# A change to a kernel

A Trainium2 kernel in Tile for eight cores. Each change is traced through the code before it is run; then its result is given, and at the end why.

## The inputs

From the reference program:

~~~python
D_MODEL = 2048
BATCH = 1
SEQ = 256
DEPTH = 2
GRID_W = 64
CTX_LEN = 256
EXPAND = 2
D_INNER = EXPAND * D_MODEL
A_WIDTH = D_INNER // 2
H_A = 8
DV_A = A_WIDTH // H_A
DK_A = DV_A // 2
QK_WIDTH = H_A * DK_A
B_WIDTH = D_INNER - A_WIDTH
G_B = 8
GB_DIM = B_WIDTH // G_B
EVEN_IN = 2 * QK_WIDTH + 2 * A_WIDTH + 2 * B_WIDTH
C_WIDTH = D_INNER
ODD_IN = 4 * C_WIDTH
CONV_W = 3
CHUNK = 128
ROPE_BASE = 10000.0
EPS = 1e-6
N_EVEN = (DEPTH + 1) // 2
N_ODD = DEPTH // 2
kernel_name = "hybrid_retnet_fnet_shortconv_prefix_dit"
_drawn_inputs = setup_float32
def setup_float32(seed: int = 0) -> dict:
    key = jax.random.key(0)
    ks = jax.random.split(key, 15)
    def nrm(k, shape, scale):
        return jax.random.normal(k, shape, jnp.float32) * scale
    base = jnp.asarray(np.log(-np.log1p(-2.0 ** (-5.0 - np.arange(H_A)))), jnp.float32)
    return {
        'x': nrm(ks[0], (BATCH, SEQ, D_MODEL), 1.0),
        'c': nrm(ks[1], (BATCH, D_MODEL), 1.0),
        'ctx': nrm(ks[2], (BATCH, CTX_LEN, D_MODEL), 1.0),
        'c_ctx': nrm(ks[3], (D_MODEL,), 1.0),
        'ada_w': nrm(ks[4], (DEPTH, D_MODEL, 3 * D_MODEL), 0.5 * D_MODEL ** -0.5),
        'ada_b': nrm(ks[5], (DEPTH, 3 * D_MODEL), 0.02),
        'norm_w': 1.0 + nrm(ks[6], (DEPTH, D_MODEL), 0.02),
        'ev_w_in': nrm(ks[7], (N_EVEN, D_MODEL, EVEN_IN), D_MODEL ** -0.5),
        'ret_decay_logit': base[None, None, :] + nrm(ks[8], (N_EVEN, 2, H_A), 0.1),
        'fno_w': nrm(ks[9], (N_EVEN, G_B, GB_DIM, GB_DIM), GB_DIM ** -0.5),
        'ev_w_out': nrm(ks[10], (N_EVEN, D_INNER, D_MODEL), D_INNER ** -0.5),
        'od_w_in': nrm(ks[11], (N_ODD, D_MODEL, ODD_IN), D_MODEL ** -0.5),
        'conv_w': nrm(ks[12], (N_ODD, CONV_W, C_WIDTH), CONV_W ** -0.5),
        'od_w_out': nrm(ks[13], (N_ODD, C_WIDTH, D_MODEL), C_WIDTH ** -0.5),
        'final_norm_w': 1.0 + nrm(ks[14], (D_MODEL,), 0.02),
    }
def setup_float32(seed=0):
    import zlib
    import numpy as np
    out = dict(_drawn_inputs(seed))
    spreads = {}
    factors = {'norm_w': 4.967, 'final_norm_w': 2.785}
    for name, (base, spread) in spreads.items():
        noise = np.random.default_rng([zlib.crc32(name.encode()), seed]).standard_normal(out[name].shape)
        drawn = base * np.exp(spread * noise) if base else spread * noise
        out[name] = __import__('jax').numpy.asarray(drawn.astype(out[name].dtype))
    for name, factor in factors.items():
        out[name] = (out[name] * factor).astype(out[name].dtype)
    return out
def setup_inputs():
    return {k: jnp.asarray(v).astype(jnp.bfloat16) for k, v in setup_float32(0).items()}
~~~

## The kernel

This version passes the check below.

~~~python
import numpy as np
import ml_dtypes
import concourse.bass as bass
import concourse.tile as tile
from concourse import mybir
BF = mybir.dt.bfloat16
F32 = mybir.dt.float32
I32 = mybir.dt.int32
ACTF = mybir.ActivationFunctionType
ALU = mybir.AluOpType
AX = ("core_a", "core_b", "hbm")
GROUPS = [list(range(8))]
EPS = 1e-6
WARM = 5
WARM2 = 1
DEPTH = 4
D = 2048
NC = 16
SYNC = mybir.DependencyInfo(mybir.DependencyClass.Sync, mybir.DependencyReason.DATA)
def input_shard_spec():
    return {
        "norm_w": (None, AX),
        "ret_decay_logit": (None, None, AX),
        "fno_w": (None, AX, None, None),
        "conv_w": (None, None, AX),
        "od_w_out": (None, AX, None),
    }
def _consts():
    p = np.arange(128)
    cols = {}
    out = []
    pos = 0
    def add(name, a):
        nonlocal pos
        a = np.asarray(a, np.float32).reshape(128, -1)
        cols[name] = (pos, pos + a.shape[1])
        pos += a.shape[1]
        out.append(a)
    t = np.arange(256)
    inv = 10000.0 ** (-np.arange(32) / 32.0)
    ang = np.concatenate([(t // 64)[:, None] * inv, (t % 64)[:, None] * inv], -1).T
    j = np.arange(2)[None, :] * 128 + p[:, None]
    w = 2 * np.pi * (j[:, :, None] * t[None, None, :] % 256) / 256.0
    add("fh", np.stack([np.cos(w), np.sin(w)], 2)[:, :, :, 0:129])
    add("cos", np.concatenate([np.cos(ang), np.cos(ang)], 0))
    add("sin", np.concatenate([-np.sin(ang), np.sin(ang)], 0))
    return np.concatenate(out, 1).astype(ml_dtypes.bfloat16), cols
def kernel(tc, ins, outs):
    nc = tc.nc
    carr, ccol = _consts()
    cdram = nc.inline_tensor(carr, name="kconst")
    ET = mybir.EngineType
    with tc.sbuf_pool(name="sb", bufs=1) as sb, tc.psum_pool(name="ps", bufs=4) as pp, tc.manual_schedule(
        engines={ET.PE, ET.DVE, ET.Activation, ET.SP, ET.Pool}
    ):
        _body(tc, nc, ins, outs[0], sb, pp, cdram, ccol)
def _body(tc, nc, ins, out, sb, pp, cdram, ccol):
    def T(shape, dt, name, **kw):
        return sb.tile(shape, dt, name=name, **kw)
    def PS(shape=(128, 512), dt=F32):
        return pp.tile(list(shape), dt, name="ps", tag="ps", bufs=4)
    def OP():
        return pp.tile([128, 512], F32, name="op", tag="op", bufs=4)
    def mm(o, lhsT, rhs, start, stop):
        nc.tensor.matmul(o, lhsT, rhs, start=start, stop=stop)
    chain = []
    hold = []
    depths = [6]
    def wl(dst, src):
        depth = depths[0]
        ins_ = nc.sync.dma_start(out=dst, in_=src)
        while hold:
            tc.add_manual_dep(ins_.ins, hold.pop().ins.name, SYNC, reason="exchange first")
        if len(chain) >= depth:
            tc.add_manual_dep(ins_.ins, chain[-depth].ins.name, SYNC, reason="bounded queue")
        chain.append(ins_)
    def load_cols(dst, w, c0, n, pieces=4, mid=None):
        s = w[:, bass.ds(pid * n + c0, n)].rearrange("(k p) n -> p k n", p=128)
        st = NC // pieces
        for i in range(pieces):
            wl(dst[:, i * st : (i + 1) * st, :], s[:, i * st : (i + 1) * st, :])
            if mid and i == 0:
                mid()
    def rms(ss, nm, w=1):
        t = T([128, w], F32, nm)
        u = T([128, w], F32, nm + "e")
        nc.vector.tensor_scalar(u[:], ss, EPS, None, ALU.add)
        nc.gpsimd.tensor_tensor(t[:], u[:], mhalf[:, 0:w], ALU.pow)
        return t
    mhalf = T([128, 2], F32, "mhalf")
    nc.vector.memset(mhalf[:], -0.5)
    wzt = T([128, 3, 512], BF, "wzt", tag="cwr")
    wz = wzt[:, 0, :]
    nc.vector.memset(wz, 0.0)
    epst = T([128, 1], F32, "epst")
    nc.vector.memset(epst[:], EPS)
    holder = {}
    def gather(sem, dst, src, pattern, sizes=None):
        cc = holder["cc"]
        inc = cc.remote_dma_broadcast_einops(dst, src, remote_sem=cc.sems[sem], repeat=pattern, sizes=sizes)
        cc.wait_inc(cc.sems[sem], inc, acquire=[dst])
    def a2a(sem, dst, src, pattern="R (S i) f -> S (R i) f"):
        cc = holder["cc"]
        inc = cc.remote_dma_broadcast_einops(dst, src, remote_sem=cc.sems[sem], rearrange=pattern)
        cc.wait_inc(cc.sems[sem], inc, acquire=[dst])
    mod0 = T([128, 8, 8], F32, "mod0")
    mod1 = T([128, 8, 4], F32, "mod1")
    g0t = T([128, 8, 256], BF, "g0t", tag="gt")
    fnw = T([128, 256], BF, "fnw")
    xall = T([128, 8, NC, 32], BF, "xall", tag="c")
    call = T([128, 8, NC, 32], BF, "call", tag="b")
    rx0 = [T([128, D], BF, f"rx0{h}", tag=f"rx{h}") for h in range(2)]
    h1all = [T([128, 8, NC, 16], BF, f"h1all{h}") for h in range(2)]
    block1 = tc.collective(
        replica_groups=GROUPS, sems=14,
        shared_outs=[
            mod0[:], call[:], g0t[:], mod1[:], fnw[:], rx0[0][:, 0:1024], rx0[0][:, 1024:2048],
            rx0[1][:], *(h1all[h][:, :, 8 * g : 8 * g + 8, :] for h in range(2) for g in range(2)), xall[:, :, 0:8, :], xall[:, :, 8:16, :],
        ],
    )
    holder["cc"] = block1.__enter__()
    brow = T([128, 256], BF, "brow")
    nc.gpsimd.memset(brow[:], 0.0)
    cst = T([128, ccol["sin"][1]], BF, "cst")
    def C(name):
        a, b = ccol[name]
        return cst[:, a:b]
    stage = T([32, 128], BF, "stage")
    stageb = T([16, 128], BF, "stageb")
    xs = T([128, 512], BF, "xs")
    cs0 = T([128, 512], BF, "cs0")
    lgraw = T([128, 2], BF, "lgraw")
    fno = T([128, 2, 256], BF, "fno")
    def shard(name):
        return ins[name][0, bass.ds(pid * 32, 32), :].rearrange("t (g f) -> (t g) f", g=4)
    nc.scalar.dma_start(out=cst[:], in_=cdram[:, :])
    nc.scalar.dma_start(out=fno[:], in_=ins["fno_w"][0, 0].rearrange("(k p) n -> p k n", p=128))
    nc.scalar.dma_start(out=stage[0:16, :], in_=ins["c"][0, :].rearrange("(k p) -> k p", p=128))
    nc.scalar.dma_start(out=stage[16:32, :], in_=ins["c_ctx"][:].rearrange("(k p) -> k p", p=128))
    pid = nc.sync.partition_id()
    def load_xs():
        for h in range(2):
            nc.sync.dma_start(
                out=xs[64 * h : 64 * h + 64, :],
                in_=ins["x"][0, bass.ds(pid * 16 + 128 * h, 16), :].rearrange("t (g f) -> (t g) f", g=4),
            )
    adaw = {}
    def load_bias():
        adab = ins["ada_b"][:, :].rearrange("l (s n) -> (l s) n", s=3)[:, bass.ds(pid * 256, 256)]
        nc.sync.dma_start(out=stageb[0:12, :], in_=adab.rearrange("a (j p) -> a j p", p=128))
        nc.sync.dma_start(out=stageb[12:16, :], in_=ins["norm_w"][:, :].rearrange("l (j p) -> (l j) p", p=128))
    def load_ada(l, s, mid=None, pieces=4):
        adaw[l, s] = T([128, NC, 256], BF, f"ada{l}{s}", tag="ada", bufs=3)
        load_cols(adaw[l, s][:], ins["ada_w"][l], s * D, 256, pieces, mid)
    load_ada(0, 1, load_xs, 2)
    nc.scalar.dma_start(out=lgraw[:], in_=ins["ret_decay_logit"][0, :, 0].partition_broadcast(128))
    load_ada(0, 0, None, 2)
    load_bias()
    win = T([128, NC, 1280], BF, "win", tag="win")
    wi = ins["ev_w_in"][0]
    wu = wi[:, bass.ds(pid * 256 + 6144, 256)].rearrange("(k p) n -> p k n", p=128)
    for i in range(2):
        wl(win[:, 4 * i : 4 * i + 4, 384:640], wu[:, 4 * i : 4 * i + 4, :])
    depths[0] = DEPTH
    def loads2():
        for i in range(2, 4):
            wl(win[:, 4 * i : 4 * i + 4, 384:640], wu[:, 4 * i : 4 * i + 4, :])
        def load_ctx():
            nc.sync.dma_start(out=cs0[:], in_=shard("ctx"))
            nc.sync.dma_start(out=fnr[:], in_=ins["final_norm_w"][bass.ds(pid * 256, 256)].partition_broadcast(16))
        load_cols(win[:, :, 128:384], wi, 2048, 256, mid=load_ctx)
        load_cols(win[:, :, 1024:1280], wi, 8192, 256)
        load_cols(win[:, :, 0:128], wi, 1024, 128, 2)
        load_cols(win[:, :, 640:768], wi, 0, 128, 2)
        load_ada(0, 2)
        load_cols(win[:, :, 768:1024], wi, 4096, 256)
        for k in (2, 3, 0, 1):
            for g in range(2):
                wl(
                    wo0[:, k, g * 1024 : g * 1024 + 1024],
                    ins["ev_w_out"][0][
                        bass.ds(pid * 256 + (k // 2) * 2048 + (k % 2) * 128, 128), g * 1024 : g * 1024 + 1024
                    ],
                )
        nc.sync.dma_start(out=brow[0:1, :], in_=ins["ada_b"][1:2, bass.ds(pid * 256 + 2 * D, 256)])
    fnr = T([16, 256], BF, "fnr")
    wo0 = T([128, 4, D], BF, "wo0", tag="wo")
    identf = T([128, 128], F32, "identf")
    nc.gpsimd.memset(identf[:], 1.0)
    nc.gpsimd.affine_select(
        out=identf[:], in_=identf[:], pattern=[[-1, 128]], compare_op=ALU.is_equal, fill=0.0, base=0,
        channel_multiplier=1,
    )
    blk4 = T([128, 128], F32, "blk4")
    nc.gpsimd.memset(blk4[:], 1.0)
    b4 = blk4[:].rearrange("p (a b) -> p a b", b=4)
    for base, cm, st in ((0, 1, -4), (3, -1, 4)):
        nc.gpsimd.affine_select(
            out=b4, in_=b4, pattern=[[st, 32], [0, 4]], compare_op=ALU.is_ge, fill=0.0, base=base,
            channel_multiplier=cm,
        )
    identb = T([128, 128], BF, "identb")
    nc.vector.tensor_copy(identb[:], identf[:])
    ident = identb[:]
    lnk = T([128, 1], F32, "lnk")
    nc.vector.memset(lnk[:], float(-0.5 * np.log(128.0)))
    rel = T([128, 2, 256], F32, "rel", tag="t2a")
    nc.gpsimd.iota(
        rel[:], [[-128, 2], [1, 256]], base=0, channel_multiplier=-1, allow_small_or_imprecise_dtypes=True
    )
    tio = T([128, 256], F32, "tio", tag="t1a")
    nc.gpsimd.iota(tio[:], [[1, 256]], base=1, channel_multiplier=0, allow_small_or_imprecise_dtypes=True)
    jio = T([128, 2], F32, "jio")
    nc.gpsimd.iota(jio[:], [[128, 2]], base=0, channel_multiplier=1, allow_small_or_imprecise_dtypes=True)
    perm = T([128, 128], BF, "perm")
    prv = T([128, 128], BF, "prv")
    nxt = T([128, 128], BF, "nxt")
    band = T([128, 240], BF, "band")
    blkf = T([128, 128], F32, "blkf")
    nc.vector.memset(prv[:], 0.0)
    nc.vector.memset(nxt[:], 0.0)
    nc.vector.memset(band[:], 0.0)
    id2 = identb[:].rearrange("p (b m) -> p b m", b=2)
    nc.gpsimd.tensor_copy(prv[:].rearrange("p (b m) -> p b m", b=2)[:, :, 1:64], id2[:, :, 0:63])
    nc.gpsimd.tensor_copy(nxt[:].rearrange("p (b m) -> p b m", b=2)[:, :, 0:63], id2[:, :, 1:64])
    nc.gpsimd.tensor_copy(perm[:, 0:64], identb[:, 64:128])
    nc.gpsimd.tensor_copy(perm[:, 64:128], identb[:, 0:64])
    b16 = T([128, 16], F32, "b16")
    nc.vector.tensor_reduce(
        b16[:], identf[:].rearrange("p (g j) -> p j g", j=16), axis=mybir.AxisListType.X, op=ALU.add
    )
    nc.vector.tensor_copy(band[:, 112:128], b16[:])
    nc.vector.tensor_copy(blkf[:].rearrange("p (g j) -> p g j", j=16), b16[:].unsqueeze(1).to_broadcast([128, 8, 16]))
    jio2 = T([128, 2], F32, "jio2")
    nc.vector.tensor_scalar(jio2[:], jio[:], -1.0, 255.0, ALU.mult, ALU.add)
    tio2 = T([128, 256], F32, "tio2", tag="t1b")
    nc.vector.tensor_scalar(tio2[:], tio[:], -1.0, 257.0, ALU.mult, ALU.add)
    relf = rel[:].rearrange("p a b -> p (a b)")
    rneg = T([128, 512], F32, "rneg", tag="t2b")
    nc.vector.tensor_scalar(rneg[:], relf, -1.0, 0.0, ALU.mult, ALU.max)
    warm_act = T([128, 1], F32, "warm_act")
    nc.scalar.activation(warm_act[:], lnk[:], ACTF.Tanh)
    lg = T([128, 2], F32, "lg")
    nc.scalar.activation(lg[:], lgraw[:], ACTF.Exp)
    nc.vector.tensor_scalar(lg[:], lg[:], -1.0, None, ALU.mult)
    RD = float(D) ** -0.5
    def shard_norm(src, dst, nm):
        ss = T([128, 1], F32, nm + "ss")
        sq = T([128, 512], BF, nm + "sq", tag="sq512")
        nc.scalar.activation(sq[:], src[:], ACTF.Square, scale=RD, accum_out=ss[:])
        ps = PS()
        mm(ps[:, 0:1], blk4[:], ss[:], True, True)
        r = rms(ps[:, 0:1], nm + "r")
        nc.vector.tensor_scalar(dst[:], src[:], r[:], None, ALU.mult)
    def shard_T(src, nm):
        pt = PS((128, 512), BF)
        for j in range(4):
            nc.tensor.transpose(pt[:, j * 128 : j * 128 + 128], src[:, j * 128 : j * 128 + 128], ident)
        t = T([128, NC, 32], BF, nm + "T")
        o = t[:].rearrange("p (g j) t -> p j t g", j=4)
        i = pt[:].rearrange("p (j t g) -> p j t g", j=4, g=4)
        nc.vector.tensor_copy(o[:, 0:2], i[:, 0:2])
        nc.scalar.copy(o[:, 2:4], i[:, 2:4])
        return t
    def shard_send(t, dst, sem, c0, c1):
        gather(
            sem, dst[:, :, c0:c1, :].rearrange("p r c t -> p r (c t)"),
            t[:, c0:c1, :].rearrange("p c t -> p (c t)"), "R P F -> S P R F",
        )
    def dummies(n, cols=512):
        w = PS()
        for _ in range(n):
            mm(w[:, 0:cols], wz[:, 0:128], wz[:, 0:cols], True, True)
    dummies(12)
    xn = T([128, 512], BF, "xn")
    shard_norm(xs, xn, "x")
    fh = C("fh").rearrange("p (k s c) -> p k s c", k=2, s=2)
    frev = T([128, 2, 2, 128], BF, "frev", tag="d")
    nc.vector.tensor_copy(frev[:, :, 0, :], fh[:, :, 0, 128:0:-1])
    nc.vector.tensor_scalar(frev[:, :, 1, :], fh[:, :, 1, 128:0:-1], -1.0, None, ALU.mult)
    G = T([128, 2, 2, 256], BF, "G")
    def g_mat(ct, mid=None):
        ps = PS()
        for half in range(2):
            for k in range(2):
                mm(
                    ps[:, half * 256 : half * 256 + 256],
                    frev[:, k, half, :] if ct else fh[:, k, half, 0:128], fno[:, k, :], k == 0, k == 1,
                )
            if mid and half == 0:
                mid()
        nc.scalar.mul(G[:, ct, 0, :], ps[:, 0:256], 1.0 / 256)
        nc.scalar.mul(G[:, ct, 1, :], ps[:, 256:512], -1.0 / 256)
    pst = PS((128, 32), BF)
    nc.tensor.transpose(pst[:, :], stage[:, :], ident[0:32, 0:32])
    dummies(5)
    scT = T([128, NC, 2], BF, "scT")
    vecs = T([128, 16], F32, "vecs")
    scf = T([128, NC], F32, "scf")
    chalf = T([128, 32], F32, "chalf")
    cth = T([128, 32], F32, "cth")
    nc.scalar.activation(cth[:], pst[:, 0:32], ACTF.Tanh, scale=0.5)
    nc.vector.tensor_scalar(chalf[:], pst[:, 0:32], 0.5, None, ALU.mult)
    nc.vector.scalar_tensor_tensor(
        scT[:].rearrange("p k s -> p s k"), cth[:].rearrange("p (s k) -> p s k", s=2), 1.0,
        chalf[:].rearrange("p (s k) -> p s k", s=2), ALU.add, ALU.mult,
    )
    nc.vector.scalar_tensor_tensor(scf[:], cth[:, 0:NC], 1.0, chalf[:, 0:NC], ALU.add, ALU.mult)
    zfb = T([128, 2, 2], F32, "zfb")
    xif = T([128, 2, 256], F32, "xif", tag="t2d")
    dmat = T([128, 512], F32, "dmat", tag="t2c")
    nc.scalar.activation(zfb[:, 0, :], jio2[:], ACTF.Exp, scale=lg[:, 0:1], bias=lnk[:])
    nc.scalar.activation(zfb[:, 1, :], jio[:], ACTF.Exp, scale=lg[:, 1:2], bias=lnk[:])
    nc.scalar.activation(xif[:, 0, :], tio[:], ACTF.Exp, scale=lg[:, 0:1])
    nc.scalar.activation(xif[:, 1, :], tio2[:], ACTF.Exp, scale=lg[:, 1:2])
    xT = shard_T(xn, "x")
    shard_send(xT, xall, 11, 0, 8)
    ps0 = [OP() for _ in range(4)]
    pack0 = T([128, 2, 4], F32, "pack0")
    def gemv0(s, j, lo, hi):
        o = ps0[2 * s + j][:, 0:2]
        for k in range(lo, hi):
            mm(o, adaw[0, s][:, k, j * 128 : j * 128 + 128], scT[:, k, :], k == 0, k == NC - 1)
    for lo in (0, 8):
        for j in range(2):
            gemv0(1, j, lo, lo + 8)
    nc.vector.tensor_scalar(relf, relf, 0.0, lg[:, 0:1], ALU.max, ALU.mult)
    nc.vector.scalar_tensor_tensor(relf, rneg[:], lg[:, 1:2], relf, ALU.mult, ALU.add)
    nc.scalar.activation(dmat[:], relf, ACTF.Exp, bias=lnk[:])
    nc.scalar.activation(warm_act[:], lnk[:], ACTF.Silu)
    for j in range(2):
        gemv0(0, j, 0, 8)
    def vec_T():
        dummies(2)
        pstb = PS((128, 16), BF)
        nc.tensor.transpose(pstb[:, :], stageb[:, :], ident[0:16, 0:16])
        nc.vector.tensor_copy(vecs[:], pstb[:])
    g_mat(0, vec_T)
    dummies(2)
    for j in range(2):
        a = pack0[:, j, 0:2]
        nc.vector.tensor_scalar(a, ps0[2 + j][:, 0:2], 1.0, vecs[:, 2 + j : 3 + j], ALU.add, ALU.add)
        nc.vector.tensor_scalar(a, a, vecs[:, 12 + j : 13 + j], None, ALU.mult)
    for j in range(2):
        gemv0(0, j, 8, NC)
    for j in range(2):
        nc.vector.tensor_scalar(pack0[:, j, 2:4], ps0[j][:, 0:2], vecs[:, j : j + 1], None, ALU.add)
    if True:
        gather(0, mod0[:], pack0[:].rearrange("p a b -> p (a b)"), "R P F -> S P R F")
        hold.append(holder["cc"].last_trigger)
        loads2()
        m0 = mod0[:].rearrange("p r (j v) -> p (r j) v", j=2)
        shard_send(xT, xall, 12, 8, 16)
        own = T([128, 4, 128], BF, "own")
        nc.gpsimd.memset(own[:], 0.0)
        for h in range(2):
            for e in range(2):
                v = own[:, 2 * h + e, :].rearrange("p (g e i) -> p g e i", g=4, e=2)[:, :, e, :]
                nc.gpsimd.memset(v, 1.0)
                nc.gpsimd.affine_select(
                    out=v, in_=v, pattern=[[-1, 4], [-4, 16]], compare_op=ALU.is_equal, fill=0.0, base=-64 * h,
                    channel_multiplier=1,
                )
        g_mat(1)
        dummies(WARM)
        cwr = T([128, 3, 512], BF, "cwr", tag="cwr")
        nc.sync.dma_start(out=cwr[0:1, :, :], in_=ins["conv_w"][:, :, :])
        def modulate(dst, src, v, act):
            for c in range(NC):
                if c in act:
                    nc.scalar.activation(
                        dst(c), src(c), ACTF.Identity, scale=m0[:, c, v : v + 1], bias=m0[:, c, 2 + v : 3 + v],
                    )
                else:
                    nc.vector.tensor_scalar(
                        dst(c), src(c), m0[:, c, v : v + 1], m0[:, c, 2 + v : 3 + v], ALU.mult, ALU.add
                    )
        hx = T([128, NC, 256], BF, "hx", tag="a")
        modulate(
            lambda c: hx[:, c, :].rearrange("p (h r i) -> p r h i", h=2, r=8),
            lambda c: xall[:, :, c, :].rearrange("p r (h i) -> p r h i", h=2), 0, (1, 4, 7, 10, 13),
        )
        vu = T([128, 2, 512], BF, "vu")
        def proj_tok(col, mid=None, at=6):
            ps = [OP(), OP()]
            for k in range(NC):
                if k == at and mid:
                    mid()
                for tt in range(2):
                    mm(
                        ps[tt][:, 0:256], hx[:, k, tt * 128 : tt * 128 + 128], win[:, k, col : col + 256],
                        k == 0, k == NC - 1,
                    )
            return ps
        raw = {}
        def proj_kq(name, col):
            ps = PS()
            for k in range(NC):
                mm(ps[:, 0:256], win[:, k, col : col + 128], hx[:, k, :], k == 0, k == NC - 1)
            raw[name] = T([128, 256], BF, name + "raw")
            nc.scalar.copy(raw[name][:], ps[:, 0:256])
        psu = proj_tok(384)
        for tt in range(2):
            nc.scalar.copy(vu[:, tt, 256:512], psu[tt][:, 0:256])
        psv = proj_tok(128, lambda: shard_norm(cs0, cs0, "c"), 13)
        for tt in range(2):
            nc.scalar.copy(vu[:, tt, 0:256], psv[tt][:, 0:256])
        cwf = cwr[:].rearrange("p w n -> p (w n)")
        nc.gpsimd.partition_broadcast(cwf, cwf[0:1, :])
        A = T([128, 2, 2, 256], BF, "A")
        for ct in range(2):
            ps = PS()
            for tt in range(2):
                mm(
                    ps[:, 0:258].rearrange("p (s c) -> p s c", s=2),
                    vu[:, tt, 256 + ct * 128 : 256 + ct * 128 + 128], fh[:, tt], tt == 0, tt == 1,
                )
            pv = ps[:, 0:258].rearrange("p (s c) -> p s c", s=2)
            nc.scalar.copy(A[:, ct, :, 0:129], pv)
            nc.vector.tensor_copy(A[:, ct, 0, 129:256], pv[:, 0, 127:0:-1])
            nc.vector.tensor_scalar(A[:, ct, 1, 129:256], pv[:, 1, 127:0:-1], -1.0, None, ALU.mult)
        psg = proj_tok(1024, lambda: shard_send(shard_T(cs0, "c"), call, 1, 0, NC), 4)
        sgf = T([128, 512], BF, "sgf")
        for tt in range(2):
            nc.scalar.activation(sgf[:, tt * 256 : tt * 256 + 256], psg[tt][:, 0:256], ACTF.Silu)
        pof = PS()
        for tt in range(2):
            n = 0
            for ct in range(2):
                for half in range(2):
                    mm(
                        pof[:, tt * 256 : tt * 256 + 256],
                        A[:, ct, half, tt * 128 : tt * 128 + 128], G[:, ct, half, :], n == 0, n == 3,
                    )
                    n += 1
        yf = T([128, 512], BF, "yf")
        nc.vector.tensor_tensor(yf[:], pof[:], sgf[:], ALU.mult)
        proj_kq("k", 0)
        hc = T([128, NC, 256], BF, "hc", tag="d")
        modulate(
            lambda c: hc[:, c, :].rearrange("p (r t) -> p r t", r=8), lambda c: call[:, :, c, :], 1, (1, 4, 7, 10, 13)
        )
        proj_kq("q", 640)
        pt = PS((128, 512), BF)
        for k in range(4):
            nc.tensor.transpose(pt[:, k * 128 : k * 128 + 128], yf[:, k * 128 : k * 128 + 128], ident)
        ytf = T([128, 4, 128], BF, "ytf")
        nc.scalar.copy(ytf[:].rearrange("p a b -> p (a b)"), pt[:])
        rot = {}
        pr = {}
        qs = T([128, 2, 256], BF, "qs")
        def rope():
            for name in ("k", "q"):
                pr[name] = PS()
                mm(pr[name][:, 0:256], perm[:], raw[name][:], True, True)
            for name in ("k", "q"):
                t1 = T([128, 256], F32, name + "t1", tag="t1a")
                nc.vector.tensor_tensor(t1[:], raw[name][:], C("cos"), ALU.mult)
                t2 = T([128, 256], F32, name + "t2", tag="t1b")
                nc.vector.tensor_tensor(t2[:], pr[name][:, 0:256], C("sin"), ALU.mult)
                rot[name] = T([128, 256], BF, name + "r")
                nc.vector.tensor_tensor(rot[name][:], t1[:], t2[:], ALU.add)
            for d in range(2):
                nc.vector.tensor_tensor(qs[:, d, :], rot["q"][:], xif[:, d, :], ALU.mult)
        def ada_col(ps, key, j, n):
            for k in range(NC):
                mm(
                    ps[:, n : n + 1], adaw[key][:, k, j * 128 : j * 128 + 128], scT[:, k, 0:1], k == 0, k == NC - 1
                )
        onesb = T([128, 128], BF, "onesb")
        nc.gpsimd.memset(onesb[:], 1.0)
        kcs = T([128, 2, 2, 128], BF, "kcs")
        vc = T([128, 2, 256], BF, "vc")
        sd = T([128, 2, 256], BF, "sd")
        psk = [OP(), OP()]
        for k in range(NC):
            for tt in range(2):
                mm(psk[tt][:, 0:384], hc[:, k, tt * 128 : tt * 128 + 128], win[:, k, 0:384], k == 0, k == NC - 1)
            if k == 5:
                rope()
            if k == 11:
                psa = PS((128, 8))
            if k in (12, 14):
                ada_col(psa, (0, 2), k // 2 - 6, k // 2 - 6)
            if k == 15:
                col0 = T([128, 2], BF, "col0")
                nc.vector.tensor_tensor(col0[:], psa[:, 0:2], vecs[:, 4:6], ALU.add)
                psc = PS()
                for jt in range(2):
                    mm(
                        psc[:, jt * 256 : jt * 256 + 256], rot["k"][:, jt * 128 : jt * 128 + 128], rot["q"][:], True, True
                    )
                nc.vector.tensor_tensor(sd[:].rearrange("p a b -> p (a b)"), psc[:], dmat[:], ALU.mult)
        for tt in range(2):
            for d in range(2):
                nc.vector.tensor_scalar(kcs[:, tt, d, :], psk[tt][:, 0:128], zfb[:, d, tt : tt + 1], None, ALU.mult)
            nc.scalar.copy(vc[:, tt, :], psk[tt][:, 128:384])
        def gate(tt, lo, hi, ps):
            for k in range(lo, hi):
                mm(
                    ps[:, 0:256], hx[:, k, tt * 128 : tt * 128 + 128], win[:, k, 768:1024], k == 0, k == NC - 1
                )
        yc, rso, por = {}, {}, {}
        oss = T([128, 2], F32, "oss")
        sqo = T([128, 256], BF, "sqo")
        def outputs(tt):
            s = slice(tt * 128, tt * 128 + 128)
            por[tt] = PS()
            for jt in range(2):
                mm(por[tt][:, 0:256], sd[:, jt, s], vu[:, jt, 0:256], jt == 0, False)
            for d in range(2):
                mm(por[tt][:, 0:256], qs[:, d, s], st[:, d, :], False, d == 1)
            nc.scalar.activation(
                sqo[:], por[tt][:, 0:256], ACTF.Square, scale=1.0 / 16, accum_out=oss[:, tt : tt + 1]
            )
            rso[tt] = rms(oss[:, tt : tt + 1], f"rso{tt}")
        sgr = {}
        def gate_silu(tt, ps):
            sgr[tt] = T([128, 256], BF, "sgr", tag=f"sgr{tt}")
            nc.scalar.activation(sgr[tt][:], ps[:, 0:256], ACTF.Silu)
        def gate_out(tt):
            yc[tt] = T([128, 256], BF, "ycr", tag=f"ycr{tt}")
            nc.vector.scalar_tensor_tensor(yc[tt][:], por[tt][:, 0:256], rso[tt][:], sgr[tt][:], ALU.mult, ALU.mult)
        def y_T(y, tag, n=4):
            pt = PS((128, n * 128), BF)
            for k in range(n):
                nc.tensor.transpose(pt[:, k * 128 : k * 128 + 128], y[:, k * 128 : k * 128 + 128], ident)
            yt = T([128, n, 128], BF, "yt", tag=tag)
            nc.vector.tensor_copy(yt[:].rearrange("p a b -> p (a b)"), pt[:])
            return yt
        def evac(part, c0, n, ps, gate_):
            return nc.vector.tensor_tensor(
                part[:, c0 : c0 + n], ps[:, 0:n],
                gate_[:, c0 // 256 : (c0 + n) // 256, :].rearrange("p a b -> p (a b)"), ALU.mult,
            )
        def outproj(yt, w, part, gate_, qs_, split=1):
            n = 512 // split
            for c0 in [q * 512 + i * n for q in qs_ for i in range(split)]:
                ps = OP()
                for k in range(4):
                    mm(ps[:, 0:n], yt[:, k, :], w(k)[:, c0 : c0 + n], k == 0, k == 3)
                evac(part, c0, n, ps, gate_)
        def outproj_f(tt, qs_):
            for q in qs_:
                op[tt, q] = OP()
                for k in range(2):
                    mm(op[tt, q][:], ytf[:, 2 * tt + k, :], wo0[:, 2 + k, q * 512 : q * 512 + 512], k == 0, False)
        def outproj_r(yt, part, tt, qs_):
            for q in qs_:
                for k in range(2):
                    mm(op[tt, q][:], yt[:, k, :], wo0[:, k, q * 512 : q * 512 + 512], False, k == 1)
                e = evac(part, q * 512, 512, op[tt, q], g0t)
            return e
        op = {}
        pga = [PS()]
        gate(0, 0, 12, pga[0])
        psr = PS()
        for v in range(2):
            mm(psr[:, v * 128 : v * 128 + 128], col0[:, v : v + 1].to_broadcast([128, 128]), ident, True, True)
        pack0g = T([128, 256], BF, "pack0g")
        nc.scalar.copy(pack0g[:], psr[:, 0:256])
        gather(2, g0t[:], pack0g[:], "R p f -> S p R f")
        gather(13, fnw[:], fnr[:], "R p f -> S (R p) f")
        gate(0, 12, NC, pga[0])
        st = T([128, 2, 256], BF, "st")
        psS = PS()
        for d in range(2):
            for tt in range(2):
                mm(psS[:, d * 256 : d * 256 + 256], kcs[:, tt, d, :], vc[:, tt, :], tt == 0, tt == 1)
        nc.scalar.copy(st[:].rearrange("p a b -> p (a b)"), psS[:])
        gate_silu(0, pga[0])
        pga.append(PS())
        gate(1, 0, 6, pga[1])
        outputs(0)
        gate_out(0)
        outproj_f(0, range(4))
        gate(1, 6, 8, pga[1])
        def sel(q):
            return band[:, 112 - 16 * q : 240 - 16 * q]
        def total(r, base, ps=None, qs_=range(8), last=7):
            if ps is None:
                ps = PS()
                for n, (a, b) in enumerate(base):
                    mm(ps[:, 0:256], a, b, n == 0, False)
            for q in qs_:
                mm(ps[:, 0:256], sel(q), r[:, q * 256 : q * 256 + 256], False, q == last)
            return ps
        def mean_sq(x, nm):
            s2 = T([128, 1], F32, "s2" + nm)
            sq = T([128, 256], BF, "sq" + nm, tag="sq", bufs=2)
            nc.scalar.activation(sq[:], x, ACTF.Square, scale=RD, accum_out=s2[:])
            return s2
        def token_rms(s2, nm):
            ps = PS()
            mm(ps[:, 0:1], blkf[:], s2[:], True, True)
            t = T([128, 1], F32, "tr" + nm)
            u = T([128, 1], F32, "tre" + nm)
            nc.vector.tensor_scalar(u[:], ps[:, 0:1], EPS, None, ALU.add)
            nc.gpsimd.tensor_tensor(t[:], u[:], mhalf[:, 0:1], ALU.pow)
            return t
        def token_rms_act(s2, nm):
            ps = PS()
            mm(ps[:, 0:1], blkf[:], s2[:], True, True)
            t = T([128, 1], F32, "tr" + nm)
            nc.scalar.activation(t[:], ps[:, 0:1], ACTF.Abs_reciprocal_sqrt, bias=epst[:])
            return t
        yt0 = y_T(yc[0], "ytr0", 2)
        gate(1, 8, 10, pga[1])
        part = [T([128, D], BF, f"part0{h}", tag="bd"[h]) for h in range(2)]
        early = outproj_r(yt0, part[0], 0, (0, 1))
        a2a(4, rx0[0][:, 0:1024], part[0][:, 0:1024])
        outproj_r(yt0, part[0], 0, (2, 3))
        a2a(5, rx0[0][:, 1024:2048], part[0][:, 1024:2048])
        gate(1, 10, NC, pga[1])
        gate_silu(1, pga[1])
        outputs(1)
        gate_out(1)
        load_ada(1, 1)
        load_ada(1, 0)
        hold.append(early)
        odc = T([128, NC, 512], BF, "odc", tag="odc")
        odw = ins["od_w_in"][0]
        cgs = odw[:, bass.ds(pid * 512 + 4096, 512)].rearrange("(k p) n -> p k n", p=128)
        def load_cg(lo, hi):
            for i in range(lo, hi):
                wl(odc[:, 2 * i : 2 * i + 2, :], cgs[:, 2 * i : 2 * i + 2, :])
        load_cg(0, 6)
        odx = T([128, NC * 1280], BF, "odx", tag="win")
        odB = odx[:, 0 : NC * 1024].rearrange("p (k n) -> p k n", k=NC)
        zwb = odx[:, NC * 1024 :].rearrange("p (h w n) -> p h w n", h=2, w=4)
        xts = odw[:, bass.ds(pid * 512 + 8192, 512)].rearrange("(k p) n -> p k n", p=128)
        def load_xt(lo, hi):
            for i in range(lo, hi):
                wl(odB[:, 2 * i : 2 * i + 2, 512:1024], xts[:, 2 * i : 2 * i + 2, :])
        x1hl = {}
        def send_n1(r1, psy, h):
            n1 = T([128, 256], BF, f"n1{h}")
            nc.scalar.activation(n1[:], psy[:, 0:256], ACTF.Copy, scale=r1[:])
            return n1
        def send_n1T(n1, psy, h):
            pt = PS((128, 256), BF)
            for f in range(2):
                nc.tensor.transpose(pt[:, f * 128 : f * 128 + 128], n1[:, f * 128 : f * 128 + 128], ident)
            n1T = T([128, NC, 16], BF, f"n1T{h}")
            o = n1T[:].rearrange("p (q f) i -> p f q i", f=2)
            i = pt[:].rearrange("p (f q i) -> p f q i", f=2, q=8)
            for g in range(2):
                cp = nc.scalar.copy(o[:, :, 4 * g : 4 * g + 4, :], i[:, :, 4 * g : 4 * g + 4, :])
                gather(
                    7 + 2 * h + g, h1all[h][:, :, 8 * g : 8 * g + 8, :].rearrange("p r c i -> p r (c i)"),
                    n1T[:, 8 * g : 8 * g + 8, :].rearrange("p c i -> p (c i)"), "R P F -> S P R F",
                )
            return cp
        def x1_hi(psy, h):
            hi = T([128, 256], BF, f"x1hi{h}")
            nc.scalar.copy(hi[:], psy[:, 0:256])
            return hi
        def x1_lo(psy, hi, h):
            lo = T([128, 256], BF, f"x1lo{h}")
            nc.vector.tensor_tensor(lo[:], psy[:, 0:256], hi[:], ALU.subtract)
            x1hl[h] = ((ident, hi[:]), (ident, lo[:]))
        def mine(h):
            return [(own[:, 2 * h + e, :], xs[:, e * 256 : e * 256 + 256]) for e in range(2)]
        psa = PS((128, 8))
        for j in range(2):
            ada_col(psa, (1, 1), j, j)
        outproj_f(1, (0, 1))
        psy = total(rx0[0], mine(0), None, range(4))
        outproj_f(1, (2,))
        total(rx0[0], None, psy, range(4, 8))
        s2 = mean_sq(psy[:, 0:256], "a0")
        hi = x1_hi(psy, 0)
        ada_col(psa, (1, 0), 0, 2)
        yt1 = y_T(yc[1], "ytr1", 2)
        r1 = token_rms(s2, "a0")
        x1_lo(psy, hi, 0)
        ada_col(psa, (1, 0), 1, 3)
        pack1 = T([128, 4], F32, "pack1")
        nc.vector.scalar_tensor_tensor(pack1[:, 0:2], psa[:, 0:2], 1.0, vecs[:, 8:10], ALU.add, ALU.add)
        nc.vector.tensor_tensor(pack1[:, 2:4], psa[:, 2:4], vecs[:, 6:8], ALU.add)
        nc.vector.tensor_tensor(pack1[:, 0:2], pack1[:, 0:2], vecs[:, 14:16], ALU.mult)
        gather(3, mod1[:], pack1[:], "R p f -> S p R f")
        n1 = send_n1(r1, psy, 0)
        outproj_f(1, (3,))
        outproj_r(yt1, part[1], 1, (0,))
        hold.append(send_n1T(n1, psy, 0))
        outproj_r(yt1, part[1], 1, (1,))
        outproj_r(yt1, part[1], 1, (2, 3))
        a2a(6, rx0[1][:], part[1][:])
        load_cg(6, 8)
        load_xt(0, 8)
        h1c = [T([128, NC, 128], BF, f"h1c{h}", tag="ac"[h]) for h in range(2)]
        def modulate1(h, acts):
            for c in range(NC):
                o = h1c[h][:, c, :].rearrange("p (r i) -> p r i", r=8)
                i = h1all[h][:, :, c, :]
                a = mod1[:, c // 2, c % 2 : c % 2 + 1]
                b = mod1[:, c // 2, 2 + c % 2 : 3 + c % 2]
                if c in acts:
                    nc.scalar.activation(o, i, ACTF.Identity, scale=a, bias=b)
                else:
                    nc.vector.tensor_scalar(o, i, a, b, ALU.mult, ALU.add)
        def proj1(w, col, h, lo=0, hi=NC, ps=None, n=512):
            ps = ps or PS()
            for k in range(lo, hi):
                mm(ps[:, 0:n], h1c[h][:, k, :], w[:, k, col : col + n], k == 0, k == NC - 1)
            return ps
        cg, z, zw, cs, y1, s1 = {}, {}, {}, {}, {}, {}
        def cg_out(h, ps):
            cg[h] = T([128, 512], BF, "cg", tag=("sd", "yf")[h])
            nc.scalar.copy(cg[h][:], ps[:])
        def z_out(h, ps):
            z[h] = T([128, 512], BF, "z", tag=("xT", "cT")[h])
            nc.vector.tensor_tensor(z[h][:], ps[:], cg[h][:], ALU.mult)
            zw[h] = zwb[:, h, :, :]
            for w in range(3):
                nc.vector.tensor_tensor(zw[h][:, w, :], z[h][:], cwr[:, w, :], ALU.mult)
        warm2 = OP()
        for _ in range(WARM2):
            mm(warm2[:], ident, xs[:], True, True)
        modulate1(0, (0, 3, 6, 10, 13))
        cg_out(0, proj1(odc, 0, 0))
        psy = total(rx0[1], mine(1))
        s2 = mean_sq(psy[:, 0:256], "a1")
        hi = x1_hi(psy, 1)
        ps = proj1(odB, 512, 0, 0, 3)
        r1 = token_rms(s2, "a1")
        x1_lo(psy, hi, 1)
        n1 = send_n1(r1, psy, 1)
        proj1(odB, 512, 0, 3, 9, ps)
        hold.append(send_n1T(n1, psy, 1))
        load_cols(odB[:, :, 0:512], odw, 12288, 512, 8)
        load_ada(1, 2)
        proj1(odB, 512, 0, 9, NC, ps)
        modulate1(1, (1, 4, 7, 10, 13))
        z_out(0, ps)
        accs = [T([128, 256], F32, "acc", tag=t) for t in ("cs0", "sgf")]
        for k in range(NC):
            a = accs[k % 2]
            w = adaw[1, 2][:, k, :]
            if k == 1:
                nc.vector.tensor_scalar(a[:], w, scf[:, 1:2], None, ALU.mult)
            else:
                nc.vector.scalar_tensor_tensor(
                    a[:], w, scf[:, k : k + 1], a[:] if k else brow[:], ALU.mult, ALU.add
                )
        acc1 = accs[0]
        nc.vector.tensor_tensor(acc1[:], accs[0][:], accs[1][:], ALU.add)
        acc_hl = [T([128, 256], BF, "acc" + n, tag=n + "raw") for n in "kq"]
        nc.vector.tensor_copy(acc_hl[0][:], acc1[:])
        nc.vector.tensor_tensor(acc_hl[1][:], acc1[:], acc_hl[0][:], ALU.subtract)
        cg_out(1, proj1(odc, 0, 1))
    block1.__exit__(None, None, None)
    g1t = T([128, 8, 256], BF, "g1t", tag="gt")
    rx1 = [T([128, D], BF, f"rx1{h}", tag=f"rx{h}") for h in range(2)]
    oall = T([128, 2, 8, 256], BF, "oall", tag="odc")
    rall = T([128, 8], F32, "rall")
    odb = T([128, NC, 512], BF, "odb", tag="wo")
    load_cols(odb[:], odw, 0, 512, 8)
    wo1 = [T([128, 2, D], BF, f"wo1{k}", tag="ada", bufs=3) for k in range(2)]
    for g in range(2):
        for k in range(4):
            wl(
                wo1[k // 2][:, k % 2, g * 1024 : g * 1024 + 1024],
                ins["od_w_out"][0, 128 * k : 128 * k + 128, g * 1024 : g * 1024 + 1024],
            )
    with tc.collective(
        replica_groups=GROUPS, sems=10,
        shared_outs=[
            g1t[:], rx1[0][:], rx1[1][:, 0:1024], rx1[1][:, 1024:1536], rx1[1][:, 1536:2048], oall[:, 0, :, :],
            oall[:, 1, 0:4, :], oall[:, 1, 4:6, :], oall[:, 1, 6:8, :], rall[:],
        ],
    ) as cc:
        holder["cc"] = cc
        z_out(1, proj1(odB, 512, 1))
        def g_out(h, ps):
            s1[h] = T([128, 512], BF, "s1", tag=("t1a", "t1b")[h])
            nc.scalar.activation(s1[h][:], ps[:], ACTF.Silu)
        def conv(h):
            pc = PS()
            mm(pc[:], prv[:], zw[h][:, 0, :], True, False)
            mm(pc[:], nxt[:], zw[h][:, 2, :], False, True)
            cs[h] = T([128, 512], F32, "cs", tag=("t2c", "t2d")[h])
            nc.vector.tensor_tensor(cs[h][:], pc[:], zw[h][:, 1, :], ALU.add)
            nc.vector.tensor_tensor(cs[h][:], cs[h][:], s1[h][:], ALU.mult)
        def y_mul(h, ps):
            y1[h] = T([128, 512], BF, "y1", tag=("t2a", "t2b")[h])
            nc.vector.tensor_tensor(y1[h][:], ps[:], cs[h][:], ALU.mult)
        def w1(k):
            return wo1[k // 2][:, k % 2, :]
        def finish_rms(h, psz):
            s2 = mean_sq(psz[:, 0:256], f"b{h}")
            return s2
        def finish_norm(h, psz, s2):
            zf = T([128, 256], F32, f"zf{h}", tag=("qs", "st")[h])
            nc.vector.tensor_tensor(zf[:], psz[:, 0:256], fnw[:], ALU.mult)
            r2 = token_rms_act(s2, f"b{h}")
            o2 = T([128, 256], BF, f"o2{h}")
            nc.vector.tensor_scalar(o2[:], zf[:], r2[:], None, ALU.mult)
            return o2
        def finish_send(sem, h, o2, q0, q1):
            gather(
                sem, oall[:, h, q0:q1, :], o2[16 * q0 : 16 * q1, :], "R (q i) f -> S (R i) q f",
                {"q": q1 - q0, "i": 16},
            )
        def store(eng, h, q0, q1):
            return eng.dma_start(
                out=out[0, 128 * h : 128 * h + 128, 256 * q0 : 256 * q1],
                in_=oall[:, h, q0:q1, :].rearrange("p q f -> p (q f)"),
            )
        g_out(0, proj1(odB, 0, 0))
        conv(0)
        pg1 = proj1(odB, 0, 1, 0, 8)
        psr = PS()
        for n, a in enumerate(acc_hl):
            mm(psr[:, 0:256], onesb[:], a[:], n == 0, n == 1)
        pack2 = T([128, 256], BF, "pack2")
        nc.scalar.copy(pack2[:], psr[:, 0:256])
        gather(0, g1t[:], pack2[:], "R p f -> S p R f")
        ps = proj1(odb, 0, 0)
        y_mul(0, ps)
        proj1(odB, 0, 1, 8, 13, pg1)
        yt0 = y_T(y1[0], "kcs")
        proj1(odB, 0, 1, 13, NC, pg1)
        g_out(1, pg1)
        nc.scalar.activation(warm_act[:], epst[:], ACTF.Abs_reciprocal_sqrt)
        parts = [T([128, D], BF, f"part1{h}", tag="bd"[h]) for h in range(2)]
        outproj(yt0, w1, parts[0], g1t, range(4))
        a2a(1, rx1[0][:], parts[0][:])
        conv(1)
        y1[1] = T([128, 512], BF, "y1", tag="t2b")
        yt1 = T([128, 4, 128], BF, "yt", tag="vc")
        def y_half(g, ps):
            f = slice(256 * g, 256 * g + 256)
            nc.vector.tensor_tensor(y1[1][:, f], ps[:, 0:256], cs[1][:, f], ALU.mult)
        def y_half_T(g):
            pt = PS((128, 256), BF)
            for k in range(2):
                c = 256 * g + 128 * k
                nc.tensor.transpose(pt[:, k * 128 : k * 128 + 128], y1[1][:, c : c + 128], ident)
            nc.vector.tensor_copy(yt1[:, 2 * g : 2 * g + 2, :].rearrange("p a b -> p (a b)"), pt[:])
        y_half(0, proj1(odb, 0, 1, n=256))
        psz0 = total(rx1[0], x1hl[0])
        s20 = finish_rms(0, psz0)
        ps = proj1(odb, 256, 1, 0, 8, n=256)
        y_half_T(0)
        o20 = finish_norm(0, psz0, s20)
        finish_send(5, 0, o20, 0, 8)
        proj1(odb, 256, 1, 8, NC, ps, 256)
        y_half(1, ps)
        pieces = ((0, 4), (4, 6), (6, 8))
        psz = [total(rx1[1], x1hl[1], None, ()) for _ in pieces]
        y_half_T(1)
        outproj(yt1, w1, parts[1], g1t, (0, 1))
        a2a(2, rx1[1][:, 0:1024], parts[1][:, 0:1024])
        outproj(yt1, w1, parts[1], g1t, (2,))
        a2a(3, rx1[1][:, 1024:1536], parts[1][:, 1024:1536])
        outproj(yt1, w1, parts[1], g1t, (3,), 2)
        a2a(4, rx1[1][:, 1536:2048], parts[1][:, 1536:2048])
        store(nc.sync, 0, 0, 4)
        zu = T([128, 256], BF, "zu")
        s21 = T([128, 1], F32, "s2b1")
        sq1 = T([128, 256], BF, "sqb1", tag="sq", bufs=2)
        for n, (q0, q1) in enumerate(pieces):
            total(rx1[1], None, psz[n], range(q0, q1), q1 - 1)
            r = slice(16 * q0, 16 * q1)
            nc.scalar.activation(sq1[r, :], psz[n][r, 0:256], ACTF.Square, scale=RD, accum_out=s21[r, :])
            nc.vector.tensor_tensor(zu[r, :], psz[n][r, 0:256], fnw[r, :], ALU.mult)
            finish_send(6 + n, 1, zu, q0, q1)
        ps = PS()
        mm(ps[:, 0:1], blkf[:], s21[:], True, True)
        r1 = T([16, 8], F32, "r1")
        nc.scalar.activation(
            r1[:], ps[0:16, 0:1].to_broadcast([16, 8]), ACTF.Abs_reciprocal_sqrt, bias=epst[0:16, :]
        )
        gather(9, rall[:], r1[:], "R i f -> S (R i) f")
        st0 = store(nc.sync, 0, 4, 8)
        tc.add_manual_dep(st0.ins, holder["cc"].last_trigger.ins.name, SYNC, reason="exchange first")
        for j in (0, 3, 1, 2):
            o = oall[:, 1, 2 * j : 2 * j + 2, :]
            if j == 3:
                nc.scalar.activation(o, o, ACTF.Copy, scale=rall[:, 0:1])
            else:
                nc.vector.tensor_scalar(o, o, rall[:, 0:1], None, ALU.mult)
            store((nc.sync, nc.scalar)[j == 3], 1, 2 * j, 2 * j + 2)
~~~

## The check

Each version is built for the chip and then run in the instruction-level simulator with its race detector on. The run must end, and the outputs must be finite and agree with the reference within bounds. A version can fail by a data race, a semaphore race, a deadlock, NaN or inf, wrong values, a read of memory that it has not written, or a refusal by the build. The simulator fills memory that was never written with NaN and refuses most reads of bytes that still belong to an earlier tile. Tile gives a tile its slot at its first write; tiles of one tag take their slots in the order in which the code first writes them, while other ready work may be reordered; a deadlock over slots is found when the kernel is built.

## Change 1, to the kernel above

~~~diff
--- before.py
+++ after.py
@@ -91,7 +91,7 @@
     nc.vector.memset(mhalf[:], -0.5)
     wzt = T([128, 3, 512], BF, "wzt", tag="cwr")
     wz = wzt[:, 0, :]
-    nc.vector.memset(wz, 0.0)
+    nc.vector.memset(wzt[:], 0.0)
     epst = T([128, 1], F32, "epst")
     nc.vector.memset(epst[:], EPS)
     holder = {}
@@ -364,7 +364,9 @@
         g_mat(1)
         dummies(WARM)
         cwr = T([128, 3, 512], BF, "cwr", tag="cwr")
-        nc.sync.dma_start(out=cwr[0:1, :, :], in_=ins["conv_w"][:, :, :])
+        nc.sync.dma_start(
+            out=cwr[:].rearrange("(a b) w n -> a b w n", b=32)[:, 0], in_=ins["conv_w"][0].partition_broadcast(4)
+        )
         def modulate(dst, src, v, act):
             for c in range(NC):
                 if c in act:
@@ -406,7 +408,7 @@
         for tt in range(2):
             nc.scalar.copy(vu[:, tt, 0:256], psv[tt][:, 0:256])
         cwf = cwr[:].rearrange("p w n -> p (w n)")
-        nc.gpsimd.partition_broadcast(cwf, cwf[0:1, :])
+        nc.vector.stream_shuffle(cwf.bitcast(F32), cwf.bitcast(F32), [0] * 32)
         A = T([128, 2, 2, 256], BF, "A")
         for ct in range(2):
             ps = PS()
~~~

### Trace

1. The diff, hunk by hunk.
   - Hunk 1: the memset of `wz` (row 0 of `wzt`) becomes a memset of all of `wzt[:]`, 128 × 3 × 512 bf16, tag `cwr`.
   - Hunk 2: the `conv_w` DMA on the sync queue now fills four partitions of `cwr` instead of partition 0.
   - Hunk 3: Pool's `partition_broadcast(cwf, cwf[0:1, :])` becomes a Vector `stream_shuffle`, in place, on `cwf` viewed as fp32.

2. Hunk 1. Is the memset legal and in bounds? It covers 1536 bf16, or 3072 bytes, on 128 partitions. `wzt` already has that shape, so the slot does not grow. `dummies` reads `wz` only, still zero. The memset precedes every dummy matmul. This closes.

3. Hunk 2, shapes. `conv_w` is sharded on its last axis, so `ins["conv_w"][0]` is [3, 512], and `partition_broadcast(4)` makes [4, 3, 512]. On the destination, `"(a b) w n -> a b w n", b=32` gives a=4, b=32; `[:, 0]` leaves [4, 3, 512] at partitions 0, 32, 64 and 96. The partition step is in dim 0, which is where the Trainium skill's DMA page says the DGE takes partitions from. Each destination element is named once; repeating the source is allowed. The shapes agree.

4. Hunk 2, slot turnover. The pool has `bufs=1`, so `wzt` and `cwr` share one slot. `cwr` gets it at this DMA. The last use of `wz` is `dummies(WARM)`, one line above; later warm-up matmuls (`warm2`) read `ident` and `xs`. The release of `wzt` therefore waits on matmuls that do finish, and no later read of `wzt` remains.

5. Could moving the wait from Pool to Vector make a cycle? The shuffle waits for the DMA, which stands on the sync queue behind `loads2()`. Those loads write fresh tiles: `win` columns, `wo0`, `cs0`, `fnr`, `brow`, and the third of three `ada` buffers. Their extra waits are on earlier loads in `chain` and on the gather of `pack0`, whose Vector work is earlier than the shuffle. None needs a Vector instruction behind the shuffle. It may stall, but no cycle appears.

6. Hunk 3, operand form. 1536 bf16 become 768 fp32 per partition, starting at the tile start. Both operands are in SBUF and cover the same partitions. The mask has 32 zeros, so each quadrant's output takes that quadrant's partition 0; the DMA put the weights on exactly those four. Values would come out right: row w of `cwr` is tap w everywhere, as `z_out` expects. Pairs of ordinary bf16 weights, read as fp32, have the exponent of the upper one, so they are finite.

7. Hunk 3, who wrote the bytes that the shuffle reads? Its input is `cwf`, the whole of `cwr`, 128 partitions.
   - Partition 0: written by the DMA under `cwr`.
   - Partition 1: no write under `cwr` before the shuffle.
   - Partition 32: written by the DMA.
   - Partition 33, and 127 at the end: no write under `cwr`.
   So 124 of 128 partitions are read without a write to this tile. Their last writer is the widened memset, made through `wzt`, an earlier tile of the same tag.

8. Does that memset save the read? It removes NaN as raw contents, since the bytes hold zero. It does not make them bytes of `cwr`: `cwr` is a separate `T(...)` call that takes the slot at its DMA, and that DMA claims four partitions only. The stated check refuses most reads of bytes still belonging to an earlier tile. The old form read `cwf[0:1, :]` alone, all written by its DMA, and Pool wrote the remaining partitions. The mask discards the values from the other partitions, yet the operand names them and the engine streams all lanes. Whether the check looks only at the selected partitions is the one open point; the access pattern says 128.

9. After the shuffle, `z_out` reads `cwr[:, w, :]` on Vector, behind it through the tile dependency. Nothing else reads `cwr`.

10. Weighing. Shapes, ordering, slot handover and resulting values hold. The fault found is the shuffle's read of 124 partitions whose bytes are still those of `wzt`; it occurs on every schedule, before any output. The forecast is a refused read of another tile's data, with some room for a check that follows the mask or accepts the zeroed bytes.

Verdict before the run: it reads memory that it has not written, or goes out of bounds (chance of passing: 29 in 100).

### Result

The version read memory that it had not written, or went out of bounds.

~~~text
concourse.bass_interp.WorkerFailure: Worker process crashed during simulation: 1 (exit code 1), 2 (exit code 1), 3 (exit code 1), 5 (exit code 1), 6 (exit code 1), 7 (exit code 1), 8 (exit code 1)
Worker 1 raised RuntimeError: Attempt to read data for sbuf tensor cwr_414 (id: 69) accessed memory that's potentially conflicting with
- wzt_104 (line 59, id: 7)
(The other workers' errors are in this exception's `raised`, and on stderr.)
~~~

## Trying a fix

Steps 7 and 8 found this: cwr_414 is the shuffle's 128-partition input, and wzt_104 owns the 124 partitions that the DMA left alone. The repair must put zeros and weights in one tile. Reusing wzt as cwr does so with the widened memset.

~~~diff
--- before.py
+++ after.py
@@ -364,5 +364,5 @@
         g_mat(1)
         dummies(WARM)
-        cwr = T([128, 3, 512], BF, "cwr", tag="cwr")
+        cwr = wzt
         nc.sync.dma_start(
             out=cwr[:].rearrange("(a b) w n -> a b w n", b=32)[:, 0], in_=ins["conv_w"][0].partition_broadcast(4)
~~~

With one tile, the memset has written every byte that the shuffle reads, and no earlier tile owns any of them. The DMA must still wait for the dummy matmuls that read wz; an ordinary write-after-read dependency now replaces the slot handover. No space is added. The remaining risk lies in the shuffle itself, in place over four quadrants on an fp32 view, which the refused read may have hidden; its mask and finite values look right. Chance of passing: 88 in 100.

The patched version passed the check.

The run confirms that the shuffle may read all 128 partitions once `cwr = wzt` leaves one tile; the patched version was not run on a chip. The patch removes the ownership fault, keeps all three hunks in force and adds no wait to the DMA, which waited for the dummies' reads of `wz` before as well. As far as the printed code shows, the slot, the bytes and the instructions stay the same. The patch changes only which tile owns the bytes, so it makes the program acceptable to the check and does not change what a chip would compute. The cause's "must put zeros" is too strong, since a DMA that filled all 128 partitions would need no zeros.

## Why change 1 failed

The rule that decides the case, that most reads of bytes still belonging to an earlier tile are refused, the shuffle's among them, comes from the stated check and the result. Before the change, `partition_broadcast(cwf, cwf[0:1, :])` read only the partition that its DMA had filled, and wrote the rest under the tile that `z_out` reads.

A chip would probably not be harmed by the failing lines: the slot physically holds zeros there, and the mask `[0] * 32`, as step 6 reads it, takes only each quadrant's partition 0. This is inferred from the code and from that reading of the mask.

The trace in hindsight. The forecast before the first run was right. Steps 7 and 8 decided it and hold, and the recount agrees: 128 − 4 = 124, and 1536 bf16 are 3072 bytes or 768 fp32. Step 8 left open whether the check follows the mask; the result settles that neither the zeroed bytes nor the mask saved the read. Step 6 rests on a reading of the shuffle mask; the pass of the patched version, which keeps that shuffle, supports it. Step 5's list of waits is short: the load of `brow[0:1, :]` also waits for `nc.gpsimd.memset(brow[:], 0.0)`, which stands early in the code and makes no cycle, so the step's conclusion holds.

To carry over. When a change makes an instruction read more of a tile than before, as here from one partition to all 128, check that all the bytes its operand names were written under that tile; a fill made through an earlier tile of the same tag does not count.
